# A change to a kernel

A Trainium2 kernel in Tile. Each change is traced through the code before it is run; then its result is given, and at the end why.

## The inputs

From the reference program:

~~~python
D_MODEL = 1024
BATCH = 1
SEQ = 1024
DEPTH = 2
A_HEADS = 4
A_QK_DIM = 64
A_V_DIM = 2 * A_QK_DIM
A_QK_COLS = A_HEADS * 2 * A_QK_DIM
A_WIDTH = A_HEADS * A_V_DIM
ROPE_THETA = 500000.0
ROPE_DIM = A_QK_DIM // 4
Q_BLOCK = 128
NEG_INF = -1e30
C_WIDTH = 512
CONV_WIDTH = 3
R_HEADS = 4
R_QK_DIM = 64
R_V_DIM = 2 * R_QK_DIM
R_QK_COLS = R_HEADS * R_QK_DIM
R_WIDTH = R_HEADS * R_V_DIM
R_CHUNK = 128
RET_THETA = 10000.0
N_BRANCH = 3
BRANCH_WIDTH = 512
EPS = 1e-6
SPLIT_SIZES = (A_QK_COLS, A_QK_COLS, A_WIDTH, A_WIDTH,
               C_WIDTH, C_WIDTH, C_WIDTH, C_WIDTH,
               R_QK_COLS, R_QK_COLS, R_WIDTH, R_WIDTH,
               N_BRANCH * D_MODEL)
IN_COLS = sum(SPLIT_SIZES)
D_MIX = D_MODEL
CONV_WIDTH_2 = D_MIX // 4
CONV_GROUPS = 4
CONV_K = 31
MLA_HEADS = 8
MLA_NOPE = 64
MLA_ROPE = 32
MLA_QK = MLA_NOPE + MLA_ROPE
MLA_V = 64
MLA_WIDTH = MLA_HEADS * MLA_V
Q_LORA = 768
KV_LORA = 256
ROPE_THETA_2 = 10000.0
SG_HEADS = 4
SG_CHUNK = 128
def setup_inputs(seed=0):
    out = dict(first_inputs(seed))
    for name, value in second_inputs(seed + 1).items():
        if name != "x":
            out[name + "_2"] = value
    return out
def setup_inputs(seed=0):
    import zlib
    import numpy as np
    out = dict(_drawn_inputs(seed))
    spreads = {}
    factors = {'attn_subln_g': 8.0,
     'final_norm_g': 3.452,
     'conv_b_2': 4.823,
     'conv_ln_g_2': 35.232,
     'conv_ln_b_2': 64.0,
     'conv_pw_b_2': 45.36,
     'q_norm_g_2': 4.593,
     'qk_q_g_2': 5.279,
     'qk_k_g_2': 4.459,
     'sg_ln_g_2': 64.0,
     'sg_ln_b_2': 200.0,
     'sg_b_2': 6.468,
     'branch_norm_g_2': 5.282}
    for name, (base, spread) in spreads.items():
        noise = np.random.default_rng([zlib.crc32(name.encode()), seed]).standard_normal(out[name].shape)
        drawn = base * np.exp(spread * noise) if base else spread * noise
        out[name] = __import__('jax').numpy.asarray(drawn.astype(out[name].dtype))
    for name, factor in factors.items():
        out[name] = (out[name] * factor).astype(out[name].dtype)
    return out
~~~

## The kernel

This version passes the check below. Parts that the changes do not touch are left out, as marked.

~~~python
import math
from contextlib import ExitStack
import numpy as np
import concourse.bass as bass
import concourse.tile as tile
from concourse import mybir
from concourse._compat import with_exitstack
F32 = mybir.dt.float32
F32R = mybir.dt.float32r
I32 = mybir.dt.int32
AF = mybir.ActivationFunctionType
ALU = mybir.AluOpType
# ... lines 13 to 15 left out
P = 128
T = 1024
HW = 512
KD = 8
# ... lines 20 to 29 left out
PLAN = {
# ... lines 31 to 41 left out
}
WA = [
    [2, 0.7, 0.5, 0.22, 1.25, 2.5, 4, 5, 0, 9.8, 1.4, 8.82, 1, 3.25, 2.75, 2.5, 4.9, 2.81, 6.3, 5.6, 1, 2.5, 0.5, 0.5],
    [1, 0.69, 0.35, 0, 2, 3, 2.5, 2.25, 0, 2.7, 0, 4.15, 0, 1.5, 5.4, 2.5, 2.95, 4, 9, 1.38, 2, 0, 5.88, 0],
    [2, 0.98, 1, 0.17, 2, 7, 2, 5, 0, 0, 0, 6.3, 2.05, 2, 2.5, 2.95, 3.5, 2.4, 4.15, 4, 0, 1.7, 1, 6.97],
    [2, 1.4, 3, 0, 1.4, 2.8, 4, 2.8, 0, 10.5, 1, 4.91, 1.05, 2, 1.75, 2.5, 3.5, 4, 3.15, 4, 1.7, 1, 1.2, 4.42],
]
WR = [
    [1, 1.35, 1, 2, 1, 1, 0.95, 1, 2],
    [1.2, 1, 0.5, 2.8, 1.7, 0.7, 1, 1, 1],
# ... lines 52 to 60 stand in the diff
    def __init__(self, ctx, tc):
        self.ctx, self.tc, self.nc = ctx, tc, tc.nc
        self.n = self.j = 0
        self.hp = ctx.enter_context(tc.tile_pool(name="hp", bufs=1))
        self.wp = ctx.enter_context(tc.tile_pool(name="wp", bufs=3))
        self.rp = ctx.enter_context(tc.tile_pool(name="rp", bufs=2))
        self.dp = ctx.enter_context(tc.tile_pool(name="dp", bufs=1, space=DRAM))
        self.pj = ctx.enter_context(tc.tile_pool(name="pj", bufs=1, space=PSUM))
        self.pb = ctx.enter_context(tc.tile_pool(name="pb", bufs=4, space=PSUM))
        self.pm = ctx.enter_context(tc.tile_pool(name="pm", bufs=2, space=PSUM))
# ... lines 71 to 75 left out
    def t(self, pool, tag, shape, dt=F32, bufs=None):
        kw = {} if bufs is None else {"bufs": bufs}
        return pool.tile(shape, dt, tag=tag, name=self.uid(tag), **kw)
    def reserve(self, pool, tags):
        for tag, shape, dt, bufs in tags:
# ... lines 81 to 94 left out
    def dram(self, shape, s="d"):
        u = self.uid(s)
        return self.dp.tile(shape, F32, tag=u, name=u)
    def psj(self, i=None):
        self.j = 1 - self.j if i is None else i
# ... lines 100 to 104 left out
    def scores(self, nk, p, mask, m, products):
        for i, n0 in enumerate(range(0, nk, HW)):
# ... lines 107 to 109 left out
            self.nc.vector.tensor_tensor_reduce(
                out=p[:, n0:n1], in0=ps, in1=mask[:, HW + P + n0 - n1:] if n1 == nk else mask[:, 0:HW], scale=1.0,
                scalar=m[:, i - 1:i] if i else 3.0e38, op0=ALU.add, op1=ALU.min, accum_out=m[:, i:i + 1])
        return m[:, i:i + 1]
    def hi(self, out, x, scale=1.0):
        if isinstance(scale, float) and scale == 1.0:
            self.nc.scalar.activation(out, x, AF.Copy)
        else:
            self.nc.scalar.activation(out, x, AF.Copy, scale=scale)
    def lo(self, out, x, hi, scale=None, eng=None):
        eng = eng or self.nc.vector
        if scale is None:
            eng.tensor_tensor(out=out, in0=x, in1=hi.bitcast(F32), op=ALU.subtract)
        else:
            eng.scalar_tensor_tensor(out=out, in0=x, scalar=scale, in1=hi.bitcast(F32),
                                     op0=ALU.mult, op1=ALU.subtract)
    def split(self, pool, src, shape, tags, bufs=None, eng=None):
        raw = self.t(pool, tags[2], shape, F32, 2)
        self.nc.sync.dma_start(out=raw, in_=src)
# ... lines 129 to 133 left out
    def weights(self, src, cols, eng=None):
        raw = self.t(self.wp, "wr", [P, 1024], F32, WB[0])[:, :cols]
        self.nc.sync.dma_start(out=raw, in_=src)
        h = self.t(self.wp, "wh", [P, 1024], F32R, WB[1])[:, :cols]
        l = self.t(self.wp, "wl", [P, 1024], F32R, WB[2])[:, :cols]
        self.hi(h, raw)
        self.lo(l, raw, h, eng=eng or self.nc.gpsimd)
        return h, l
# ... lines 142 to 146 left out
    def unit(self, w, H, half, nk=KD, out=None):
        wh, wl = w
        ps = self.psj() if out is None else out
        for k in range(nk):
            s = slice(k * P, (k + 1) * P)
            hh, hl = H[half][k]
            self.mm3(ps, wh[:, s], wl[:, s], hh, hl, k == 0, k == nk - 1)
        return ps
    def units(self, ws, H, half):
        pss = [self.psj() if i < 2 and half == 0 else self.psb() for i in range(len(ws))]
        for k, i in [(k, i) for k in range(KD) for i in range(len(ws))]:
            s = slice(k * P, (k + 1) * P)
            self.mm3(pss[i], ws[i][0][:, s], ws[i][1][:, s], *H[half][k], k == 0, k == KD - 1)
        return pss
    def pair_weights(self, src0, src1, cols, pool):
        v, n = self.nc.vector, cols // 2
        raws = [self.t(self.wp, "wr", [P, 1024], F32, WB[0])[:, :cols], self.t(pool, "wr1", [P, 1024], F32, 2)[:, :cols]]
        for raw, src in zip(raws, (src0, src1)):
            self.nc.sync.dma_start(out=raw, in_=src)
        a11, a12, a21, a22 = (raw[:, i * n:(i + 1) * n] for raw in raws for i in range(2))
        ss = self.t(pool, "ss", [P, 1024], F32, 2)[:, :cols]
        s4 = self.t(pool, "s4", [P, HW], F32, 2)[:, :n]
        s2, s3 = ss[:, :n], ss[:, n:]
        v.tensor_tensor(out=s3, in0=a11, in1=a21, op=ALU.subtract)
        v.tensor_tensor(out=a21, in0=a21, in1=a22, op=ALU.add)
        v.tensor_tensor(out=s2, in0=a21, in1=a11, op=ALU.subtract)
        v.tensor_tensor(out=s4, in0=a12, in1=s2, op=ALU.subtract)
        out = []
        for x in (raws[0], ss, raws[1], s4):
            if x is s4:
                h, l = (self.t(pool, y, [P, HW], F32R, 2)[:, :n] for y in ("w4h", "w4l"))
            else:
                h = self.t(self.wp, "wh", [P, 1024], F32R, WB[1])[:, :cols]
                l = self.t(self.wp, "wl", [P, 1024], F32R, WB[2])[:, :cols]
            self.hi(h, x)
            self.lo(l, x, h, eng=self.nc.gpsimd)
            out.append((h, l))
        return out
    def product(self, ps, w, off, B, onto=False):
        for k, (bh, bl) in enumerate(B):
            s = slice(off + k * P, off + (k + 1) * P)
            self.mm3(ps, w[0][:, s], w[1][:, s], bh, bl, not onto and k == 0, k == len(B) - 1, skip_group_check=onto)
    def seven(self, ws, B, pool, use):
        w0, w23, w1, w4 = ws
        v, n = self.nc.vector, len(B["11"]) * P
        def add(out, ps, x):
            v.tensor_tensor(out=out, in0=ps, in1=x, op=ALU.add)
        X, Y = self.psb(), self.psj()
        m, u, c21 = (self.t(pool, x, [P, HW], F32, 2) for x in ("m", "u3", "c21"))
        self.product(X, w0, 0, B["11"])
        self.nc.scalar.activation(m, X, AF.Copy)
        self.product(Y, w23, 0, B["t2"])
        add(m, Y, m)
        self.product(X, w0, n, B["21"], True)
        use(0, 0, X)
        Z = self.psb()
        self.product(Z, w23, n, B["t3"])
        add(u, Z, m)
        V = self.psb()
        self.product(V, w1, 0, B["t1"])
        add(u, V, u)
        use(1, 1, u)
        self.product(Z, w1, n, B["t4"], True)
        add(c21, Z, m)
        use(1, 0, c21)
        self.product(V, w4, 0, B["22"], True)
        add(m, V, m)
        use(0, 1, m)
# ... lines 215 to 217 left out
    def rsqrt(self, m, shape, pool=None, key=""):
# ... lines 219 to 221 left out
        y = self.t(pool, "rsy" + key, sh)
        t = self.t(pool, "rst" + key, sh, bufs=1)
        q = self.t(pool, "rsq" + key, sh, bufs=1)
# ... lines 225 to 237 left out
    def square_add(self, acc, x, pool, tag="sqa", scale=1.0, bufs=1):
        sq = self.t(pool, tag if acc is None else "sq", [P, HW], bufs=1 if acc is None else bufs)
        self.nc.scalar.activation(sq, x, AF.Square, scale=scale)
        if acc is None:
# ... lines 242 to 244 left out
    def token_means(self, accs, n):
        ps = self.psm((P, 4 * len(accs)))
        for i, acc in enumerate(accs):
# ... lines 248 to 253 left out
    def spread(self, r):
        pr = self.psm((P, 4, P))
        for j in range(4):
            self.nc.tensor.transpose(pr[:, j, :], r[:, j:j + 1].to_broadcast([P, P]), self.ident)
        return pr.rearrange("p a b -> p (a b)")
# ... lines 259 to 262 left out
    def norm_to_h(self, xs, half, gain, pool, r, H):
        for k in range(KD):
            hh, hl = self.htile(half, k)
            h = self.t(pool, "hf", [P, HW], bufs=2)
            self.nc.vector.scalar_tensor_tensor(out=h, in0=xs[k], scalar=gain[:, k:k + 1], in1=r,
# ... lines 268 to 280 left out
    def stack(self, pool, x, tags, scale=None):
# ... lines 282 to 284 left out
        self.hi(a[u], x[u], scale or 1.0)
        self.hi(b[d], x[d], scale or 1.0)
        self.lo(a[d], x[u], a[u], scale)
        self.lo(b[u], x[d], b[d], scale)
# ... lines 289 to 305 left out
class Background:
    def __init__(self, c, load, H):
        self.c, self.load, self.H = c, load, H
        self.jobs, self.cur, self.w, self.left = [], None, None, 0
    def add(self, u, use):
        self.jobs.append((u, use))
        self.left += 8
    def one(self, u, use):
        w = self.w or self.load(u)
        self.w = self.load(self.jobs[0][0]) if self.jobs else None
        for f in range(2):
            ps = self.c.psj()
            for k in range(KD):
                ks = slice(k * P, (k + 1) * P)
                self.c.mm3(ps, w[0][:, ks], w[1][:, ks], *self.H[f][k], k == 0, k == KD - 1)
                if k == KD - 1:
                    use(f, ps)
                if k % 2:
                    yield
    def step(self, n):
        for _ in range(min(n, self.left)):
            if self.cur is None or next(self.cur, self) is self:
                self.cur = self.one(*self.jobs.pop(0))
                next(self.cur)
            self.left -= 1
    def between(self, stages, keep=0):
        total, weight, n, done = self.left - keep, sum(w for _, w in stages), 0, 0
        for what, w in stages:
            what()
# ... lines 335 to 338 left out
def block1_layer(c, a, l, H, rest, last):
    nc = c.nc
    v, g, s = nc.vector, nc.gpsimd, nc.scalar
    lam_init = 0.8 - 0.6 * math.exp(-0.3 * l)
    vec = c.vec1[l]
    spill = {}
    UP, DN = slice(0, 64), slice(64, 128)
    def load_unit(u):
        return c.weights(a["w1"][l, u], 1024)
    def manual():
# ... lines 349 to 364 stand in the diff
            ps = c.psm((P, 4, P))
            for j in range(m):
                nc.tensor.transpose(ps[:, j, :], src[:, (j0 + j) * P:(j0 + j + 1) * P], c.ident)
            c.hi(dst_hi[:, j0:j0 + m], ps[:, :m])
            c.lo(dst_lo[:, j0:j0 + m], ps[:, :m], dst_hi[:, j0:j0 + m])
    def store(o, key):
        spill[key] = []
        for f in range(2):
            d = c.dram([P, HW], "sp")
            nc.sync.dma_start(out=d, in_=o[:, fsl(f)])
            spill[key].append(d)
    def conv(pc, i):
        u0 = 16 + 4 * i
        ts = {}
        def values(f, ps):
            if f == 0:
                ts["u"] = c.t(pc, "u", [P, T + 2])
                g.memset(ts["u"][:, 0:2], 0.0)
            c.hi(ts["u"][:, 2 + f * HW:2 + (f + 1) * HW], ps)
        def gate_c(f, ps):
# ... lines 385 to 387 left out
            if f:
                y = ts["y"] = c.t(pc, "y", [P, T])
# ... lines 390 to 394 left out
        def gate_b(f, ps):
            y = ts["y"]
            v.tensor_tensor(out=y[:, fsl(f)], in0=ps, in1=y[:, fsl(f)], op=ALU.mult)
        def gate_z(f, ps):
            y = ts["y"]
            th = c.t(pc, "cth", [P, HW])
            s.activation(th, ps, AF.Tanh, scale=0.5)
            v.scalar_tensor_tensor(out=th, in0=th, scalar=1.0, in1=ps, op0=ALU.add, op1=ALU.mult)
            v.scalar_tensor_tensor(out=y[:, fsl(f)], in0=y[:, fsl(f)], scalar=0.5, in1=th, op0=ALU.mult, op1=ALU.mult)
            if f:
                store(y, (1, i))
        for j, use in enumerate((values, gate_c, gate_b, gate_z)):
            convs.append((u0 + j, use))
    convs = []
# ... lines 409 to 415 stand in the diff
            for f in range(2):
                s.activation(sq[f], o[:, fsl(f)], AF.Square)
            m = c.token_means(sq, 128)
            v.tensor_scalar(out=m, in0=m, scalar1=EPS, scalar2=None, op0=ALU.add)
            r.append(c.rsqrt(m, (P, 8)))
        def norm(f):
# ... lines 422 to 428 stand in the diff
    bg = Background(c, load_unit, H)
    with c.scope("C") as pc:
        with c.scope("A") as pa:
            CA = c.t(pa, "CA", [P, T]); nc.sync.dma_start(out=CA, in_=a["ropeA"][0])
            SA = c.t(pa, "SA", [P, T]); nc.sync.dma_start(out=SA, in_=a["ropeA"][1])
            mk = c.t(pa, "mk", [P, HW + P]); nc.sync.dma_start(out=mk, in_=a["mask"])
            lp = c.t(pc, "cth", [P, HW])[:, 0:256]
            nc.sync.dma_start(out=lp, in_=a["lam"][l:l + 1, :].to_broadcast([P, 256]))
            lj = c.t(pa, "lj", [P, 64])
            le = c.t(pa, "le", [P, 2])
            for i in range(2):
                v.tensor_tensor_reduce(out=lj, in0=lp[:, i * 128:i * 128 + 64], in1=lp[:, i * 128 + 64:i * 128 + 128],
                                       scale=1.0, scalar=0.0, op0=ALU.mult, op1=ALU.add, accum_out=le[:, i:i + 1])
# ... lines 442 to 445 left out
            gs = c.t(pa, "gs", [P, 1])
            v.tensor_scalar(out=gs, in0=vec[:, 8:9], scalar1=1.0 - lam_init, scalar2=0.5, op0=ALU.mult, op1=ALU.mult)
            maskA = [i + 8 if i < 8 else (i - 8 if i < 16 else i) for i in range(32)]
            raw = {}
            def proj(h, between=None):
                raw[h] = [None] * 3
                def use(i):
                    def evac(f, ps):
                        if f == 0:
                            raw[h][i] = c.t(pa, ("qr", "kr", "vr")[i], [P, T])
                        c.hi(raw[h][i][:, fsl(f)], ps)
                        if i < 2:
                            c.shuffle_add(pa, raw[h][i], CA, SA, f, maskA)
                    return evac
                if between is None:
                    for i in range(3):
                        bg.add(4 * h + i, use(i))
                    return
                with c.tc.high_priority(offset=FIRST_W * (l == 0)):
                    ws = [load_unit(4 * h + i) for i in range(3)]
                for f in range(2):
                    for i, ps in enumerate(c.units(ws, H, f)):
                        use(i)(f, ps)
                    if f == 0:
                        between()
            def prepare(pz, h):
                q, k, _ = raw[h]
                return c.stack(pz, q, ("q0", "q1"), -0.125), c.dup(pz, k, ("k0", "k1"), lows)
            def attend(pz, h, qs, ks, fin, nxt):
                vh = c.t(pz, "vh", [P, 8, P], F32R)
                vl = c.t(pz, "vl", [P, 8, P], F32R)
                pt, ws, o = {}, {}, []
                def scores(b):
                    nk = (b + 1) * P
                    sm = c.t(pz, "sm", [P, 6], bufs=4)
                    bq = slice(b * P, (b + 1) * P)
                    ps_ = []
                    for cc in range(2):
# ... lines 484 to 486 left out
                        p = c.t(pz, "pq"[cc], [P, T], bufs=2 - cc)
                        low = c.scores(nk, p, mk, sm[:, 2 + 2 * cc:4 + 2 * cc], products)
                        s.activation(p[:, :nk], p[:, :nk], AF.Exp, bias=low, scale=-1.0, accum_out=sm[:, cc:cc + 1])
                        ps_.append(p)
                    rs = c.t(pz, "rs", [P, 3], bufs=4)
# ... lines 492 to 497 left out
                def turned(b):
                    if b % 2 == 0:
                        ws[b // 2] = [c.t(pz, x, [P, 8, 256], F32R) for x in ("wth", "wtl")]
                    wh, wl = ws[b // 2]
                    off = (b % 2) * P
                    transposes(pt.pop(b), b + 1, wh[:, :, off:off + P], wl[:, :, off:off + P])
                def values(j):
                    if j == 0:
                        o.append(c.t(pz, "o", [P, T]))
                    wh, wl = ws.pop(j)
                    po = c.psm((P, 256))
                    nb = 2 * j + 2
                    for kb in range(nb):
                        cs = slice(0, 256) if kb < nb - 1 else slice(P, 256)
                        c.mm3(po[:, cs], vh[:, kb, :], vl[:, kb, :], wh[:, kb, cs], wl[:, kb, cs], kb == 0, kb == nb - 1)
                    s.activation(o[0][:, j * 256:(j + 1) * 256], po, AF.Copy)
                fin = list(fin)
                stages = [(lambda: transposes(raw.pop(h)[2], 8, vh, vl), WA[h][0])]
                if fin:
                    stages.append((fin.pop(0), WA[h][1]))
                for b in range(8):
                    stages.append((lambda b=b: scores(b), WA[h][4 + b]))
                    if b == 7:
                        stages.append((nxt, 0))
# ... lines 522 to 525 left out
                    if fin and b:
                        stages.append((fin.pop(0), WA[h][1 + b]))
                stages += [(lambda: turned(7), WA[h][19]), (lambda: values(3), WA[h][23])]
                return stages, o
            for i in range(4):
                conv(pc, i)
            with manual():
                proj(0, rest)
            with c.scope("AZ") as pz, manual():
                lows = c.padded(pz, ("kl0", "kl1"))
                qk, fin = [prepare(pz, 0)], ()
                for h in range(4):
                    if h in (0, 3):
                        more(CONVS[h])
                    if h == 0:
# ... lines 541 to 554 stand in the diff
        with c.scope("R") as pr, manual():
            CR = c.t(pr, "CR", [P, T]); nc.sync.dma_start(out=CR, in_=a["ropeR"][0])
            SR = c.t(pr, "SR", [P, T]); nc.sync.dma_start(out=SR, in_=a["ropeR"][1])
            m01 = c.t(pr, "m01", [P, P]); nc.sync.dma_start(out=m01, in_=a["m01"])
            xi = c.t(pr, "xi", [P, 4, P]); nc.sync.dma_start(out=xi, in_=a["xi"])
            vsc = c.t(pr, "vsc", [P, 4]); nc.sync.dma_start(out=vsc, in_=a["vsc"])
            maskR = [(i + 16) % 32 for i in range(32)]
            lows = c.padded(pr, ("ql0", "ql1"))
            base = 32
            raw = {}
            def pack(pair):
                def use(x, tag, scale):
                    def evac(f, ps):
                        if f == 0:
                            raw[x] = c.t(pr, tag, [P, T])
                        c.hi(raw[x][:, fsl(f)], ps, scale)
                        c.shuffle_add(pr, raw[x], CR, SR, f, maskR)
                    return evac
                bg.add(base + 6 * pair, use("q", "qr", 1.0))
                bg.add(base + 6 * pair + 1, use("k", "kr", 0.125))
            def values(h):
                def use(f, ps):
                    if f == 0:
                        raw["v"] = c.t(pr, "vr", [P, T])
                    c.hi(raw["v"][:, fsl(f)], ps)
                bg.add(base + 6 * (h // 2) + 2 + 2 * (h % 2), use)
            def prepare():
                return c.dup(pr, raw["q"], ("q0", "q1"), lows), c.stack(pr, raw["k"], ("k0", "k1"))
            def keys():
                kt = [c.t(pr, x, [P, 8, P], F32R) for x in ("kth", "ktl")]
                transposes(raw["k"], 8, *kt)
                return kt
            def retain(h, qk, kt, fin):
# ... lines 588 to 591 left out
                vh = c.t(pr, "vh", [P, 8, P], F32R)
                vl = c.t(pr, "vl", [P, 8, P], F32R)
                st = c.t(pr, "st", [P, 7, P], F32R)
                sps, o = {}, c.t(pr, "o", [P, T], bufs=2)
                def turned(j0):
# ... lines 597 to 599 left out
                    s.activation(vh[:, j0:j0 + 4], ps, AF.Copy, scale=vsc[:, h:h + 1])
                    v.scalar_tensor_tensor(out=vl[:, j0:j0 + 4], in0=ps, scalar=vsc[:, h:h + 1],
                                           in1=vh[:, j0:j0 + 4].bitcast(F32), op0=ALU.mult, op1=ALU.subtract)
                def scores(f):
# ... lines 604 to 608 left out
                    sf = c.t(pr, "sqf", [P, HW], bufs=2).rearrange("p (a b) -> p a b", a=4)
                    v.tensor_tensor(out=sf, in0=ps, in1=m01[:, None, :].to_broadcast([P, 4, P]), op=ALU.mult)
                    sh_ = c.t(pr, "shi", [P, 4, P], F32R, bufs=2)
                    sl_ = c.t(pr, "slo", [P, 4, P], F32R, bufs=2)
# ... lines 613 to 615 left out
                def states():
# ... lines 617 to 620 left out
                    acc = c.t(pr, "acc", [64, 7, P])
# ... lines 622 to 627 left out
                def result(f):
# ... lines 629 to 637 left out
                    v.tensor_tensor(out=o[:, fsl(f)].rearrange("p (j q) -> p j q", j=4), in0=po,
                                    in1=xi[:, h:h + 1, :].to_broadcast([P, 4, P]), op=ALU.mult)
                fin = list(fin) or [lambda: None] * 3
                def values_turned():
                    turned(0)
                    turned(4)
                order = [values_turned, fin[0], fin[1], states, lambda: scores(0), lambda: scores(1),
                         fin[2], lambda: result(0), lambda: result(1)]
                return list(zip(order, WR[h])), o
            pack(0)
            values(0)
            bg.step(bg.left - 8)
            qk, fin = prepare(), ()
            bg.step(6)
            kt = keys()
            bg.step(2)
            for h in range(4):
                if h < 3:
# ... lines 656 to 666 stand in the diff
                    kt = keys()
                    bg.step(2)
            bg.between([(st, 1) for st in fin], KEEP[5])
        with manual():
            bg.step(KEEP[5])
    gsp = {}
    M = [[None] * KD for _ in range(2)]
    with c.scope("G") as pg:
        def slot(nm, k):
            return tuple(c.t(pg, f"{nm}{x}_{k}", [P, HW], F32R) for x in "hl")
        c.reserve(pg, [("gs", [P, HW], F32, 2), ("br", [P, HW], F32, 2), ("sc", [P, HW], F32, 2)])
        with c.scope("GS") as pq, manual():
            c.reserve(pq, [("t1", [P, HW], F32, 4), ("ss", [P, 1024], F32, 2), ("wr1", [P, 1024], F32, 2),
                           ("s4", [P, HW], F32, 2)])
            def gate(u, f, src, dst=None):
                dst = c.t(pg, "gs", [P, HW], bufs=2) if dst is None else dst
                s.activation(dst, src, AF.Tanh, scale=0.5)
                gsp[u, f] = c.dram([P, HW], "sg")
                nc.sync.dma_start(out=gsp[u, f], in_=dst)
            def split(x, hl, eng):
# ... lines 687 to 694 stand in the diff
            for k in range(4):
                b12, b11, b22 = (c.t(pq, x, [P, HW], F32, 2) for x in ("m", "u3", "c21"))
                b21 = c.t(pg, "sc", [P, HW], bufs=2)
                for x, (f, kk) in ((b12, (1, k)), (b22, (1, k + 4)), (b11, (0, k)), (b21, (0, k + 4))):
                    hh, hl = H[f][kk]
                    v.tensor_tensor(out=x, in0=hh.bitcast(F32), in1=hl.bitcast(F32), op=ALU.add)
                t1.append(c.t(pq, "t1", [P, HW], F32, 4))
                v.tensor_tensor(out=b22, in0=b22, in1=b12, op=ALU.subtract)
                B["t3"].append(split(b22, slot("t3", k), v))
                v.tensor_tensor(out=t1[k], in0=b12, in1=b11, op=ALU.subtract)
                v.tensor_tensor(out=b11, in0=b22, in1=b11, op=ALU.add)
                B["t2"].append(split(b11, slot("t2", k), v))
                v.tensor_tensor(out=b21, in0=b21, in1=b11, op=ALU.subtract)
                B["t4"].append(split(b21, slot("t4", k), v))
            for u in range(4):
                ws0.append(load_unit(45 + u) if u < 3 else None)
# ... lines 711 to 722 stand in the diff
                      (lambda k: slot("t4", k), lambda k: slot("t2", k)))[br]
            out = []
            for f in range(2):
                out.append([])
                for i in range(4):
                    raw = c.t(pg, "br", [P, HW], bufs=2)
                    nc.sync.dma_start(out=raw, in_=spill[br, i][f])
                    hl = places[f](i)
                    c.hi(hl[0], raw)
                    c.lo(hl[1], raw, hl[0])
                    out[f].append(hl)
# ... lines 734 to 747 stand in the diff
                    ps = c.psb()
                    c.product(ps, (wh, wl), 0, B[f])
                    if br == 0:
                        merged[f, d] = c.t(pq, f"mg{f}_{d}", [P, HW])
                        v.scalar_tensor_tensor(out=merged[f, d], in0=gt[f], scalar=1.0, in1=ps, op0=ALU.add, op1=ALU.mult)
                    else:
                        mt = merged[f, d]
                        v.scalar_tensor_tensor(out=gt[f], in0=gt[f], scalar=1.0, in1=ps, op0=ALU.add, op1=ALU.mult)
                        v.tensor_tensor(out=mt, in0=mt, in1=gt[f], op=ALU.add)
                if d == KD - 1 and br < 2:
                    B = Bn
            for f in range(2):
                for d in range(KD):
                    mh, ml = c.htile(f, d)
                    c.hi(mh, merged[f, d], 0.5)
                    c.lo(ml, merged[f, d], mh, 0.5)
                    M[f][d] = (mh, ml)
    Hn = [[], []]
    def spread_norm(f, xs, accs, pw):
# ... lines 767 to 775 left out
        for d in range(KD):
            v.scalar_tensor_tensor(out=xs[d], in0=xs[d], scalar=c.fing[:, d:d + 1], in1=r1, op0=ALU.mult, op1=ALU.mult)
            c.xres[f][d] = c.dram([P, HW], "xr")
# ... lines 779 to 781 left out
    def outputs(pl):
        with c.scope("W") as pw:
            late = iter(())
            for f in range(2):
                xs, accs = [], [None] * (2 if last else 1)
                for d in range(KD):
                    w = c.weights(a["wo1"][l, d], 1024)
# ... lines 789 to 796 left out
                    if not last:
                        c.xres[f][d] = c.dram([P, HW], "xr")
# ... lines 799 to 807 left out
def rope_tm(c, pool, x, out, tab):
    v = c.nc.vector
    A, B, C, D = (c.t(pool, "rope" + k, [P, 8, 16]) for k in "abcd")
    for i, (o, k) in enumerate(((A, 0), (B, 1), (C, 0), (D, 1))):
        v.tensor_tensor(out=o, in0=x[:, :, 16 * k:16 * k + 16], in1=tab[:, i], op=ALU.mult)
    v.tensor_tensor(out=out[:, :, 0:16], in0=A, in1=B, op=ALU.subtract)
    v.tensor_tensor(out=out[:, :, 16:32], in0=C, in1=D, op=ALU.add)
def block2_layer(c, a, l, H, rest, out):
# ... lines 816 to 820 left out
    ysp = [[None] * KD for _ in range(2)]
    qsp, ksp, vsp = [], [], []
    csp, mixed = [], [[], []]
    M = [[None] * KD for _ in range(2)]
    def load_unit(u, eng=None):
        return c.weights(a["w2"][l, u], 1024, eng)
    def fsl(f):
        return slice(f * HW, (f + 1) * HW)
    def store(x, shape, s_):
        d = c.dram(shape, s_)
        nc.sync.dma_start(out=d, in_=x)
        return d
    def gelu2(x, t_):
# ... lines 834 to 836 left out
        s.activation(t_, t_, AF.Tanh, scale=GC)
        v.scalar_tensor_tensor(out=t_, in0=t_, scalar=1.0, in1=x, op0=ALU.add, op1=ALU.mult)
    def tm3(ps, sh, sl, wh, wl, first, last_):
        nc.tensor.matmul(ps, sh, wh, start=first, stop=False)
        nc.tensor.matmul(ps, sh, wl, start=False, stop=False)
        nc.tensor.matmul(ps, sl, wh, start=False, stop=last_)
# ... lines 843 to 845 left out
    def out_unit(f, d, x, wide=False):
        wh, wl = c.weights(a["wo2"][l, d], 1024)
        nc.sync.dma_start(out=x, in_=c.xres[f][d])
        ps = c.psb() if wide else c.psj()
        order = ORDER
        for k in order:
            ks = slice(k * P, (k + 1) * P)
            c.mm3(ps, wh[:, ks], wl[:, ks], M[f][k][0], M[f][k][1], k == order[0], k == order[-1])
# ... lines 854 to 856 left out
        if last:
            nc.sync.dma_start(out=out[:, d, fsl(f)], in_=x)
# ... lines 859 to 861 left out
    def run(*gens):
        gens = list(gens)
        while gens:
            gens = [g_ for g_ in gens if next(g_, True) is None]
    with c.scope("Z") as pz, c.scope("L") as pl:
        c.reserve(pz, [("zs", [P, T], F32, 1)])
        cs = c.t(pz, "zs", [P, T])[:, 0:256].rearrange("p (a t d) -> p a t d", a=2, t=8)
# ... lines 869 to 872 left out
        for o, tab in ((0, cq_), (32, ck_)):
            for i, (tr, part) in enumerate(((0, 0), (1, 1), (1, 0), (0, 1))):
# ... lines 875 to 886 left out
        def steps(ps, w, f):
            for k in range(KD):
                ks = slice(k * P, (k + 1) * P)
                hh, hl = H[f][k]
                c.mm3(ps, w[0][:, ks], w[1][:, ks], hh, hl, k == 0, k == KD - 1)
                if k % 2 and k < KD - 1:
                    yield
        def silu2(u, pool, tag, bank=None):
            w = load_unit(u)
            z = c.t(pool, tag, [P, T])
            for f in range(2):
                ps = c.psj(bank)
                for _ in steps(ps, w, f):
                    yield z
                th = c.t(pl, "th", [P, HW])
                s.activation(th, ps, AF.Tanh, scale=0.5)
                v.scalar_tensor_tensor(out=z[:, fsl(f)], in0=th, scalar=1.0, in1=ps, op0=ALU.add, op1=ALU.mult)
                yield z
        def gating(i, bank=None):
            z = None
            for z in silu2(4 + i, pz, "zs", bank):
                yield
            w = load_unit(6 + i)
            for f in range(2):
                mt = c.t(pl, "mx", [P, HW])
                for k, m in enumerate(mixed[f]):
# ... lines 913 to 917 left out
                g.tensor_tensor(out=gu, in0=gu, in1=z[:, fsl(f)], op=ALU.mult)
# ... lines 919 to 921 left out
        c.reserve(pl, [("th", [P, HW], F32, 1), ("mx", [P, HW], F32, 1), ("gu", [P, HW], F32, 1)])
        with c.scope("CC") as pcc, c.scope("CV") as pv, c.tc.manual_schedule(engines={mybir.EngineType.PE}):
            cwh = c.t(pv, "cwh", [P, 62])
            v.tensor_scalar(out=cwh, in0=vec[:, 8:70], scalar1=0.5, scalar2=None, op0=ALU.mult)
            def latent_part(i, gcol, acc, res, f, ps):
# ... lines 927 to 930 left out
                sq = c.t(pv, "cth", [P, HW], bufs=2) if i == 5 else c.t(pcc, "lsq" if i else f"la{f}", [P, HW])
# ... lines 932 to 938 left out
                s.activation(ch[:, fsl(f)], ps, AF.Copy, scale=gn)
                v.scalar_tensor_tensor(out=cl[:, fsl(f)], in0=ps, scalar=gn, in1=ch[:, fsl(f)].bitcast(F32),
# ... lines 941 to 946 left out
            def token_rstd(acc, width, key):
                ps = c.psm((P, 8))
                for t_ in range(8):
                    for i, x in enumerate(acc[t_ // 4]):
                        nc.tensor.matmul(ps[:, t_:t_ + 1], x[:, (t_ % 4) * P:(t_ % 4 + 1) * P], c.ones[:, 0:1],
                                         start=i == 0, stop=i == len(acc[0]) - 1)
                m = c.t(pcc, "lm" + key, [P, 8])
                v.tensor_scalar(out=m, in0=ps, scalar1=1.0 / width, scalar2=EPS, op0=ALU.mult, op1=ALU.add)
                return c.rsqrt(m, (P, 8), pcc, key)
            def glu_part(ths, ps):
                th = c.t(pv, "cth", [P, HW], bufs=2)
                s.activation(th, ps, AF.Tanh, scale=0.5)
                ths.append(th)
# ... lines 960 to 988 left out
            ws = [load_unit(u) for u in (0, 8, 9)]
            for f in range(2):
                ps = c.units(ws, H, f)
# ... lines 992 to 998 left out
            with c.scope("S") as pg:
                wk = []
                for k0, k1 in ((0, 3), (3, 6), (6, 8)):
                    wk.append((k0, k1, c.weights(a["w2t"][l, :, k0 * 288:k1 * 288], (k1 - k0) * 288)))
                sgh = c.t(pg, "sgh", [P, 4, P], F32R)
                sgl = c.t(pg, "sgl", [P, 4, P], F32R)
                sgr = c.t(pg, "mt", [P, 2, 2, P]).rearrange("p a b t -> p (a b) t")
                nc.sync.dma_start(out=sgr, in_=a["sgT"][l])
                m01 = c.t(pg, "m01", [P, P]); nc.sync.dma_start(out=m01, in_=a["m01"])
                bs = c.t(pg, "bs", [P, 2, P])
# ... lines 1009 to 1021 left out
                kx = c.t(pg, "kx", [P, 8, 32])
                def mix(t0, vh, vl):
                    mt = c.t(pg, "mt", [P, 2, 2, P])
# ... lines 1025 to 1035 left out
                    d = c.dram([2, P, 256], "mx")
                    nc.sync.dma_start(out=d.rearrange("i p t -> p i t"), in_=mt.rearrange("p i j t -> p i (j t)"))
                    mixed[t0 // 4].append(d)
                todo = []
                for t0 in range(0, 8, 2):
                    vt = c.t(pg, "vt", [P, 2, 256], bufs=2)
                    for j in range(2):
# ... lines 1043 to 1045 left out
                        for k0, k1, (wh, wl) in wk:
                            for k in range(k0, k1):
                                ws = slice((k - k0) * 288, (k - k0 + 1) * 288)
                                hh, hl = H[f][k]
                                tm3(ps[:, :288], hh[:, b], hl[:, b], wh[:, ws], wl[:, ws], k == 0, k == KD - 1)
                        s.activation(vt[:, j], ps[:, :256], AF.Copy)
                        s.activation(kx[:, t_], ps[:, 256:288], AF.Copy)
                    gt = c.t(pv, "cth", [P, HW], bufs=2).rearrange("p (j d) -> p j d", j=2)
                    gelu2(vt, gt)
                    st = c.t(pg, "st", [P, 4], bufs=2)
                    for j in range(2):
                        s.activation(gt[:, j], gt[:, j], AF.Copy, scale=0.5, accum_out=st[:, j:j + 1])
                    v.tensor_scalar(out=st[:, 0:2], in0=st[:, 0:2], scalar1=1.0 / 256, scalar2=None, op0=ALU.mult)
                    for j in range(2):
                        v.tensor_scalar(out=gt[:, j], in0=gt[:, j], scalar1=st[:, j:j + 1], scalar2=None, op0=ALU.subtract)
                        s.activation(vt[:, j], gt[:, j], AF.Square, accum_out=st[:, 2 + j:3 + j])
                    v.tensor_scalar(out=st[:, 2:4], in0=st[:, 2:4], scalar1=1.0 / 256, scalar2=EPS, op0=ALU.mult, op1=ALU.add)
                    r = c.rsqrt(st[:, 2:4], (P, 2), pg, "s")
                    vh = c.t(pg, "vh", [P, 2, 256], F32R, bufs=3)
                    vl = c.t(pg, "vl", [P, 2, 256], F32R, bufs=3)
                    for j in range(2):
                        c.hi(vh[:, j], gt[:, j], r[:, j:j + 1])
                        c.lo(vl[:, j], gt[:, j], vh[:, j], r[:, j:j + 1])
                    todo.append((t0, vh, vl))
                sq = c.t(pg, "mt", [P, 2, 2, P])[:, 0].rearrange("p j (a b) -> p (j a) b", b=32)
                s.activation(sq, kx, AF.Square)
                v.tensor_reduce(out=ssr, in_=sq, axis=AX.X, op=ALU.add)
                rope_tm(c, pg, kx, kr, ck_)
                acc, cq = [None, None], []
                for i in range(2):
                    for _ in latent(10, i, 78, acc, cq):
                        mix(*todo.pop(0))
            with c.scope("V") as pvf, c.scope("M") as pm:
                def keys(j):
                    wh, wl = c.weights(a["wukv"][l, j], 1024)
# ... lines 1081 to 1083 left out
                    for t_ in range(8):
                        ps = c.psj()
                        b = slice(t_ * P, (t_ + 1) * P)
                        for k in range(2):
                            ws = slice(k * HW, (k + 1) * HW)
                            tm3(ps, ckv[k][0][:, b], ckv[k][1][:, b], wh[:, ws], wl[:, ws], k == 0, k == 1)
                        rt = rk[:, t_:t_ + 1]
                        s.activation(kf[:, :, t_, 0:64], ps[:, 0:256].rearrange("p (h d) -> p h d", h=4), AF.Copy, scale=rt)
                        s.activation(vf[:, :, t_, :], ps[:, 256:512].rearrange("p (h d) -> p h d", h=4), AF.Copy, scale=rt)
# ... lines 1093 to 1109 left out
                def queries(j, rq):
                    wk = [c.weights(a["wuq"][l, j, :, k0 * 768:(k0 + 1) * 768], 768) for k0 in range(3)]
                    qf = c.t(pm, "qkf", [P, 4, 8, 96])
                    ss = c.t(pm, "ss", [P, 8, 4])
                    for t0 in range(0, 8, 4):
                        pss = [c.psb((P, 384)) for _ in range(4)]
                        for kk in range(3):
                            wh, wl = wk[kk]
                            for j4 in range(4):
                                ps = pss[j4]
                                b = slice((t0 + j4) * P, (t0 + j4 + 1) * P)
                                for k2 in range(2):
                                    k = 2 * kk + k2
                                    ws = slice(k2 * 384, (k2 + 1) * 384)
                                    tm3(ps, cq[k][0][:, b], cq[k][1][:, b], wh[:, ws], wl[:, ws], k == 0, k == 5)
                        for j4 in range(4):
                            t_ = t0 + j4
                            ps = pss[j4]
                            s.activation(qf[:, :, t_, :], ps.rearrange("p (h d) -> p h d", h=4), AF.Copy,
                                         scale=rq[:, t_:t_ + 1])
# ... lines 1130 to 1174 left out
        with c.scope("T") as pt:
# ... lines 1176 to 1186 left out
            def gate_mla(i, f):
# ... lines 1188 to 1190 left out
                th = c.t(pl, "th", [P, HW])
                s.activation(th, ps, AF.Tanh, scale=0.5)
                z = c.t(pt, "zm", [P, HW], bufs=3)
                v.scalar_tensor_tensor(out=z, in0=th, scalar=1.0, in1=ps, op0=ALU.add, op1=ALU.mult)
                szm[i, f] = z
                yield
            def gates(f):
                for i in range(4):
                    yield from gate_mla(i, f)
            def conv_gate():
                for o in range(2):
                    for szc[o] in silu2(16 + o, pt if o else pz, "zc1" if o else "zs"):
                        yield
            def squares(xs, scale, acc=None, eng=v):
                for x in xs:
                    sq = c.t(pt, "sqa" if acc is None else "sq", [P, HW])
                    s.activation(sq, x, AF.Square, scale=scale)
                    if acc is None:
# ... lines 1209 to 1219 left out
            def spread(r):
                pr = c.psb()
                for j in range(4):
                    nc.tensor.transpose(pr[:, j * P:(j + 1) * P], r[:, j:j + 1].to_broadcast([P, P]), c.ident)
                return pr
            def conv_tail(f):
                xs = [c.t(pt, f"cx{i}", [P, HW]) for i in range(2)]
                for i in range(2):
                    nc.sync.dma_start(out=xs[i], in_=csp[i][:, fsl(f)])
# ... lines 1229 to 1241 left out
                for i in range(2):
                    v.tensor_tensor(out=xs[i], in0=xs[i], in1=r, op=ALU.mult)
                    th = c.t(pl, "th", [P, HW])
                    s.activation(th, xs[i], AF.Tanh, scale=lnh[:, i:i + 1], bias=lnh[:, 2 + i:3 + i])
                    s.activation(xs[i], xs[i], AF.Identity, scale=lnh[:, i:i + 1], bias=lnh[:, 2 + i:3 + i])
                    v.scalar_tensor_tensor(out=xs[i], in0=th, scalar=1.0, in1=xs[i], op0=ALU.add, op1=ALU.mult)
# ... lines 1248 to 1251 left out
                wh, wl = c.weights(a["wpw"][l], 512)
                yield
                for o in range(2):
                    ps = c.psb()
                    for k in range(2):
                        ws = slice((2 * o + k) * P, (2 * o + k + 1) * P)
                        c.mm3(ps, wh[:, ws], wl[:, ws], S[k][0], S[k][1], k == 0, k == 1)
                    v.scalar_tensor_tensor(out=szc[o][:, fsl(f)], in0=ps, scalar=vec[:, 76 + o:77 + o],
                                           in1=szc[o][:, fsl(f)], op0=ALU.add, op1=ALU.mult)
                    ysp[f][o] = store(szc[o][:, fsl(f)], [P, HW], "yc")
# ... lines 1262 to 1289 left out
            def mla_done(i, f):
                y = yt[i]
                pr = c.psb()
# ... lines 1293 to 1360 left out
            def transposed(st, bl):
                if bl % 2 == 0:
                    st["w"] = c.t(pt, "wth", [P, 8, 256], F32R), c.t(pt, "wtl", [P, 8, 256], F32R)
                wh, wl = st["w"]
# ... lines 1365 to 1372 left out
            def values(st, j):
                wh, wl = st["w"]
# ... lines 1375 to 1393 left out
            todo = sorted(((t, steps_of[k]) for k, ts in PLAN.items() for t in ts if t > -2), key=lambda x: x[0])
# ... lines 1395 to 1481 left out
def tile_kernel(ctx, tc, a, out, stop=99):
# ... lines 1483 to 1495 left out
    H = [[], []]
# ... lines 1497 to 1537 left out
def tables():
# ... lines 1539 to 1542 left out
    C = np.ones((P, T), f)
# ... lines 1544 to 1578 left out
def layout(i):
    n = {k: np.asarray(x) for k, x in i.items()}
    A = tables()
# ... lines 1582 to 1638 left out
~~~

## The check

Each version is built for the chip and then run in the instruction-level simulator with its race detector on. The run must end, and the outputs must be finite and agree with the reference within bounds. A version can fail by a data race, a semaphore race, a deadlock, NaN or inf, wrong values, a read of memory that it has not written, or a refusal by the build. The simulator fills memory that was never written with NaN and refuses most reads of bytes that still belong to an earlier tile. Tile gives a tile its slot at its first write; tiles of one tag take their slots in the order in which the code first writes them, while other ready work may be reordered; a deadlock over slots is found when the kernel is built.

## Change 1, to the kernel above

~~~diff
--- before.py
+++ after.py
@@ -52,9 +52,9 @@
     [3, 1, 0.5, 0, 1.33, 2.75, 1, 1, 5.42],
     [1, 1.6, 1, 2, 3.5, 1.68, 0.5, 1, 2],
 ]
-CONVS = (2, 2, 3, 5, 0, 0, 1, 3)
+CONVS = (2, 2, 3, 5, 1, 0, 1, 2)
 FIRST_W = 100
-KEEP = (10, 0, 17, 2, 18, 8, 6)
+KEEP = (10, 0, 17, 2, 8, 0, 6)
 RSQRT_SEED = 0x5F3759DF
 R_LOG_G = [math.log(1.0 - 2.0 ** (-5 - h)) for h in range(4)]
 class Core:
@@ -349,16 +349,6 @@
         return c.tc.manual_schedule(engines={mybir.EngineType.PE})
     def fsl(f):
         return slice(f * HW, (f + 1) * HW)
-    def silu2(u, out_pool, bufs=1):
-        out = []
-        def use(f, ps):
-            if f == 0:
-                out.append(c.t(out_pool, "sz", [P, T], bufs=bufs))
-            th = c.t(pc, "cth", [P, HW])
-            s.activation(th, ps, AF.Tanh, scale=0.5)
-            v.scalar_tensor_tensor(out=out[0][:, fsl(f)], in0=th, scalar=1.0, in1=ps, op0=ALU.add, op1=ALU.mult)
-        bg.add(u, use)
-        return out
     def transposes(src, n, dst_hi, dst_lo):
         for j0 in range(0, n, 4):
             m = min(4, n - j0)
@@ -409,7 +399,7 @@
     def more(n):
         for _ in range(n):
             bg.add(*convs.pop(0))
-    def finish(pool, o, sz, gain, key):
+    def finish(pool, o, gain, key):
         r = []
         def means():
             sq = [c.t(pool, "sqf", [P, HW], bufs=2) for _ in range(2)]
@@ -422,7 +412,6 @@
             of = o[:, fsl(f)]
             v.scalar_tensor_tensor(out=of, in0=of, scalar=gain, in1=c.spread(r[0][:, 4 * f:4 * f + 4]),
                                    op0=ALU.mult, op1=ALU.mult)
-            v.tensor_tensor(out=of, in0=of, in1=sz[0][:, fsl(f)], op=ALU.mult)
             if f:
                 store(o, key)
         return means, lambda: norm(0), lambda: norm(1)
@@ -541,14 +530,11 @@
                         bg.step(KEEP[6])
                     if h < 3:
                         proj(h + 1)
-                    sz = silu2(4 * h + 3, pz)
                     if h in (1, 2):
                         more(CONVS[h])
-                    if h == 3:
-                        bg.jobs.insert(-3, bg.jobs.pop())
                     stages, o = attend(pz, h, *qk.pop(), fin, lambda: h < 3 and qk.append(prepare(pz, h + 1)))
                     bg.between(stages, KEEP[0] if h == 3 else 0)
-                    fin = finish(pz, o[0], sz, gs, (0, h))
+                    fin = finish(pz, o[0], gs, (0, h))
                 bg.between([(st, 1) for st in fin], KEEP[1])
         with manual():
             bg.step(KEEP[2])
@@ -656,11 +642,10 @@
                     values(h + 1)
                 if h == 1:
                     pack(1)
-                sz = silu2(base + 6 * (h // 2) + 3 + 2 * (h % 2), pr, 2)
                 more(CONVS[4 + h])
                 stages, o = retain(h, qk, kt, fin)
                 bg.between(stages, (0, KEEP[3], 0, KEEP[4])[h])
-                fin = finish(pr, o, sz, 0.5, (2, h))
+                fin = finish(pr, o, 0.5, (2, h))
                 if h == 1:
                     qk = prepare()
                     bg.step(KEEP[3] - 2)
@@ -687,8 +672,25 @@
                 c.hi(hl[0], x)
                 c.lo(hl[1], x, hl[0], eng=eng)
                 return hl
-            def pair(j):
-                return c.pair_weights(a["w1"][l, 44 + 2 * j], a["w1"][l, 45 + 2 * j], 1024, pq)
+            def pair(us):
+                return c.pair_weights(*(a["w1"][l, u[0]] for u in us), 1024, pq)
+            def silu(key, f, src):
+                th, o = c.t(pg, "sc", [P, HW], bufs=2), c.t(pg, "br", [P, HW], bufs=2)
+                nc.sync.dma_start(out=o, in_=spill[key][f])
+                s.activation(th, src, AF.Tanh, scale=0.5)
+                v.scalar_tensor_tensor(out=th, in0=th, scalar=1.0, in1=src, op0=ALU.add, op1=ALU.mult)
+                v.tensor_tensor(out=o, in0=o, in1=th, op=ALU.mult)
+                spill[key][f] = c.dram([P, HW], "sp")
+                nc.sync.dma_start(out=spill[key][f], in_=o)
+            def use(i, f, x):
+                u, what = us[i]
+                if what is None:
+                    gate(u - 44, f, x, None if (i, f) == (0, 0) else x)
+                else:
+                    silu(what, f, x)
+            todo = [((4 * h + 3, (0, h)), (4 * h + 7, (0, h + 1))) for h in (0, 2)]
+            todo += [((35 + 6 * p, (2, 2 * p)), (37 + 6 * p, (2, 2 * p + 1))) for p in range(2)]
+            todo += [((u, None), (u + 1, None)) for u in range(48, 68, 2)]
             ws0 = [load_unit(44)]
             B = {"11": H[0][:4], "21": H[0][4:], "22": H[1][4:], "t1": [], "t2": [], "t3": [], "t4": []}
             t1 = []
@@ -711,12 +713,12 @@
                 for f in range(2):
                     gate(u, f, c.unit(ws0[u], H, f))
                 if u == 2:
-                    nxt = pair(2)
+                    nxt = pair(todo[0])
             for k in range(4):
                 B["t1"].append(split(t1[k], c.htile(1, k), v))
-            for j in range(2, 12):
-                ws, nxt = nxt, pair(j + 1) if j < 11 else None
-                c.seven(ws, B, pq, lambda i, f, x: gate(2 * j + i, f, x, None if (i, f) == (0, 0) else x))
+            for j, us in enumerate(todo):
+                ws, nxt = nxt, pair(todo[j + 1]) if j + 1 < len(todo) else None
+                c.seven(ws, B, pq, use)
         def branch(br):
             places = ((lambda k: c.htile(0, k), lambda k: slot("t2", k)),
                       (lambda k: c.htile(0, 4 + k), lambda k: slot("t3", k)),
@@ -734,14 +736,17 @@
             return out
         with c.scope("GM") as pq, manual():
             c.reserve(pq, [("gt", [P, HW], F32, 4)])
-            merged, nxt, B = {}, c.weights(a["wb"][l, 0, 0], 512), branch(0)
-            for br, d in [(br, d) for br in range(3) for d in range(KD)]:
+            def gates(n):
                 gt = [c.t(pq, "gt", [P, HW], bufs=4) for _ in range(2)]
                 for f in range(2):
-                    nc.sync.dma_start(out=gt[f], in_=gsp[8 * br + d, f])
-                (wh, wl), n = nxt, KD * br + d + 1
+                    nc.sync.dma_start(out=gt[f], in_=gsp[n, f])
+                return gt
+            merged, nxt, gnx = {}, c.weights(a["wb"][l, 0, 0], 512), gates(0)
+            B = branch(0)
+            for br, d in [(br, d) for br in range(3) for d in range(KD)]:
+                (wh, wl), gt, n = nxt, gnx, KD * br + d + 1
                 if n < 3 * KD:
-                    nxt = c.weights(a["wb"][l, n // KD, n % KD], 512)
+                    nxt, gnx = c.weights(a["wb"][l, n // KD, n % KD], 512), gates(n)
                 if d == 3 and br < 2:
                     Bn = branch(br + 1)
                 for f in range(2):
~~~

### Trace

1. The hunks in the diff's order.
   - `CONVS` entries 4 and 7 become 1 and 2. `KEEP[4]` goes from 18 to 8 and `KEEP[5]` from 8 to 0, while `KEEP[3]` stays 2. These are job and step counts of `Background`.
   - `silu2` of block 1 is deleted (tag `sz`, its use of `cth`, one job per call).
   - `finish` loses its `sz` argument and the multiply by `sz[0]`.
   - The A loop loses the `silu2` job and the `jobs.insert(-3, ...)`.
   - The R loop loses its `silu2` job per head.
   - GS gets `pair(us)`, `silu`, `use` and `todo`. It uses tags `sc` and `br` in `pg` and new DRAM tiles `sp`.
   - The loop over pairs runs over `todo` with `use`.
   - GM gets `gates(n)`, which prefetches `gt` pairs one unit ahead (tag `gt`, 4 slots).

2. How many steps does one job take? In `one`, `if k % 2: yield` fires at k = 1, 3, 5, 7 for each of two halves, so 8 yields match `self.left += 8`. The call `use(f, ps)` stands at k = 7 before that yield. So `use(0)` runs in step 4 of a job and `use(1)` only in step 8. Weight prefetch: `self.w = self.load(self.jobs[0][0])` is valid as long as jobs are only appended. With the `insert` gone, that holds everywhere.

3. Conv jobs: `convs` holds 4 x 4 = 16 entries. The old sum is 2+2+3+5+0+0+1+3 = 16, the new one 2+2+3+5+1+0+1+2 = 16. Every conv job is issued once.

4. A loop, h = 0. Is q, k of head 1 evacuated before `nxt` calls `prepare(pz, 1)`? Jobs: 2 convs (16) and 3 projections (24), less `KEEP[6]` = 6, leave 34. The k projection ends 32 - 6 = 26 steps in. The WA[0] weights without `fin` sum to 68.38. If turned(6), turned(7) and values(2), values(3) come after `nxt`, 12.9 remains, so 55.48/68.38 of 34 is 27.6 steps, more than 26. The exact stage order is in left-out lines, as is the rounding in `between`; nothing printed shows a shortage. For h = 1 and 2 the projections stand first in the queue: 16 of 40 and 16 of 48 steps are needed. For h = 3 only 5 conv jobs run (40 steps, 10 kept), and `bg.between(..., KEEP[1])` with 0 finishes them. The queue enters R empty.

5. R, start. `pack(0)` and `values(0)` queue q, k, v: 24 steps. `bg.step(bg.left - 8)` runs 16, so q and k are both fully evacuated when `prepare()` reads them. Steps 6 and 2 then finish v around `keys()`. This start is untouched and sound.

6. R, h = 0. `values(1)` and `more(1)` give 16 steps with keep 0. The left count is 0 afterwards. `values_turned` is called as the first stage, before any step, so `vr` of head 0 is consumed before `values(1)` evacuates.

7. R, h = 1. The queue gets `values(2)` (steps 1 to 8), then `pack(1)`: q (steps 9 to 16) and k (steps 17 to 24). `more(CONVS[5])` adds none, as `CONVS[5]` is 0. Before the change, a `silu2` job followed as steps 25 to 32. Is k complete at `qk = prepare()`? `bg.between(stages, KEEP[3])` has `total = self.left - keep`. Formerly that was 32 - 2 = 30 steps, and the two kept steps belonged to `silu2`. Now it is 24 - 2 = 22, and the two kept steps are the last of the k job.

8. The k job at step 22 has made 6 of its 8 yields. `use(0)` ran at step 20: it made `raw["k"]` as a new `kr` tile and wrote columns 0 to 511 through `c.hi(raw[x][:, fsl(f)], ps, scale)` and `shuffle_add`. `use(1)`, the writer of columns 512 to 1023, has not been called.

9. Does another line run the missing steps before the read? After `between` come `qk = prepare()`, then `bg.step(KEEP[3] - 2)`, which is `step(0)`, then `kt = keys()`, and only then `bg.step(2)`. `prepare()` calls `c.stack(pr, raw["k"], ("k0", "k1"))`, whose printed lines do `self.hi(a[u], x[u], ...)` and `self.lo(...)` on the whole row of x, without a column limit. `keys()` calls `transposes(raw["k"], 8, *kt)`, which reads all 8 blocks, columns 512 to 1023 included. Both are written in the program ahead of `use(1)`. Tile derives dependencies from the order of the code, so the write becomes a later access that must wait for these reads; it cannot supply them.

10. Could the left-out lines of `between` step past `total`? They would have to exceed the keep count that the function subtracts at its head. With `keep` honoured, at most 22 steps have run. If fewer ran, the k tile would be no more complete. What do the bytes hold? The slot of the new `kr` tile carried in that half either the first pack's k or another earlier tile's bytes, or was never written there, depending on the scope pool's slot count, which is left out. Either way the new tile's second half has no writer before the read. That is a read the simulator refuses.

11. R, h = 2 and 3, briefly. h = 2: `values(3)` and one conv, 16 steps, keep 0. h = 3: two convs, 16 steps, 8 kept, then `between(fin, 0)` runs the rest. All four convs are stored before G.

12. GS. `todo` pairs (3,7), (11,15), (35,37), (41,43), then 48 to 67; gate keys 4 to 23 join 0 to 3 from the `ws0` loop, so all `gsp` entries exist. The spill keys (0,h) and (2,h) are stored by `finish` before G. In `silu`, `o` is filled by DMA before the multiply, and `th` by the activation. In `silu`, PSUM occurs as one input of a VectorE operation only at (0,0), which is allowed. `us` is bound by the loop before `seven` calls `use`.

13. GM. `gates(n)` allocates two `gt` tiles while the current pair is live: 4 slots for 4 tiles, and the older pair has been read by then. Indices run 0 to 23 under `n < 3 * KD`. This closes.

14. Weighing: the moves into GS and GM close on the printed lines. The removal of the R `silu2` job leaves `KEEP[3]` = 2 cutting into the k projection of the second pair, so `stack` and `transposes` read half a tile that nothing has written. It depends on program order alone and recurs on every schedule. A build-time slot cycle is not indicated. The expected failure is a read of unwritten or earlier-tile bytes, with NaN as the less likely label.

Verdict before the run: it reads memory that it has not written, or goes out of bounds (chance of passing: 4 in 100).

### Result

The version read memory that it had not written, or went out of bounds.

~~~text
RuntimeError: Attempt to read data for sbuf tensor kr_797_4291 (id: 514) accessed memory that's potentially conflicting with
  - kr_704_3623 (line 78, id: 455)
~~~

## Trying a fix

Steps 7 to 9 found this fault. `kr_797_4291` is the second pack's k tile, read with columns 512 to 1023 unwritten; `kr_704_3623` is the earlier `kr` tile whose bytes remain. Line 78 is the allocation in `t`. The drain must precede `prepare()`, whatever count `between` leaves.

~~~diff
--- before.py
+++ after.py
@@ -648,6 +648,6 @@
                 fin = finish(pr, o, 0.5, (2, h))
                 if h == 1:
+                    bg.step(bg.left)
                     qk = prepare()
-                    bg.step(KEEP[3] - 2)
                     kt = keys()
                     bg.step(2)
~~~

Running all remaining steps before `prepare()` calls the k job's `use(1)`, so both halves precede `stack` and `keys()` in program order. The later `bg.step(2)` finds nothing left, and head 2 starts with an empty queue. Slots and space are unchanged apart from the order of existing work. The remaining risk is a fault in the new GS or GM code, which the failed run may not have reached; its keys, counts and operands close on the printed lines. Chance of passing: 90 in 100.

The patched version passed the check.

The run confirms that the drain before `prepare()` cures the fault, and that the new GS and GM code passes with it; the patched version was not run on a chip. The last 2 steps of k now stand ahead of the reads, as they must, and `bg.step(2)` finds an empty queue at `h == 1`. A `KEEP[3]` of 0 would likely do too, depending on the left-out rounding in `between`.

## Why change 1 failed

The deciding rule lies in the code and in how Tile reads it: dependencies follow program order, so a read written ahead of its writer cannot wait for that writer. Before the change, the deleted `silu2` job stood last in the queue at `h == 1`, and the 2 steps held back were its own, so k was complete. A chip would take old bytes as half of k, so it is harmed (not run).

The trace in hindsight. Steps 7 to 9 decided it: 24 - 2 = 22 steps, `use(1)` at step 24, and only `step(0)` between the reads. Recounted, these hold, as do both `CONVS` sums of 16, the 68.38, 55.48 and 27.6 of step 4, and gate keys 4 to 23.

The result settles step 10's doubt about the slot: the half-tile lay over an earlier `kr` tile's bytes. That the patched version passes supports the closings of steps 4 and 11 to 13 in the simulator. Step 4 rested on the left-out stage order and the rounding in `between`; step 10 rested on `between` honouring its keep count, whose lines are partly left out.

To carry over. When a job is removed from a background queue that is drained to a fixed remainder, recount which job the kept steps now belong to, and whether its last write still precedes the code that reads its tile.
